# A change to a kernel

A Trainium2 kernel in raw Bass. Each change is traced through the code before it is run; then its result is given, and at the end why.

## The inputs

From the reference program:

~~~python
D_MODEL = 1024
BATCH = 1
SEQ = 256
DEPTH = 1
CHUNK = 64
N_META = 16
SB_BLOCK = 128
HEAD_DIM = 64
SB_HEADS = D_MODEL // 128
RW_HEADS = D_MODEL // 128
C_SB = SB_HEADS * HEAD_DIM
C_RW = RW_HEADS * HEAD_DIM
W_LORA = 64
A_LORA = 64
V_LORA = 32
G_LORA = 160
RW_COLS = 3 * C_RW + W_LORA + A_LORA + G_LORA
IN_COLS = 3 * C_SB + RW_COLS + 2 * D_MODEL
FFN_HIDDEN = ((8 * D_MODEL // 3 + 255) // 256) * 256
RMS_EPS = 1e-6
GN_EPS = 64e-5
GDN_HEADS = 4
GDN_DK = 128
GDN_DV = 128
HG_HEADS = 4
HG_DK = 128
HG_DV = 128
GDN_QK = GDN_HEADS * GDN_DK
GDN_V = GDN_HEADS * GDN_DV
HG_K = HG_HEADS * HG_DK
HG_V = HG_HEADS * HG_DV
D_MIX = GDN_V + HG_V
D_IN = 2 * GDN_QK + 2 * GDN_V + 2 * GDN_HEADS + 2 * HG_K + 2 * HG_V
CONV_K = 4
N_EXPERTS = 64
N_GROUPS = 8
TOPK_GROUPS = 4
TOP_K = 8
D_EXPERT = 256
D_SHARED = 256
ROUTE_SCALE = 2.5
MOE_BLOCK = 128
EPS = 1e-6
_drawn_inputs = setup_inputs
def setup_inputs(seed=0):
    out = dict(first_inputs(seed))
    for name, value in second_inputs(seed + 1).items():
        if name != "x":
            out[name + "_2"] = value
    return out
def setup_inputs(seed=0):
    import zlib
    import numpy as np
    out = dict(_drawn_inputs(seed))
    spreads = {}
    factors = {'ln_x_b': 2.996,
     'norm1_w_2': 4.291,
     'gdn_norm_w_2': 24.953,
     'hg_lb_2': 6.467,
     'hg_norm_w_2': 20.785,
     'final_norm_w_2': 8.74,
     'w_up': 2.712,
     'a0': 3.073,
     'norm2_w_2': 8.0,
     'router_bias_2': 6.68}
    for name, (base, spread) in spreads.items():
        noise = np.random.default_rng([zlib.crc32(name.encode()), seed]).standard_normal(out[name].shape)
        drawn = base * np.exp(spread * noise) if base else spread * noise
        out[name] = __import__('jax').numpy.asarray(drawn.astype(out[name].dtype))
    for name, factor in factors.items():
        out[name] = (out[name] * factor).astype(out[name].dtype)
    return out
~~~

## The kernel

This version passes the check below. Parts that the changes do not touch are left out, as marked.

~~~python
import numpy as np
import concourse.bass as bass
from concourse import mybir
from contextlib import ExitStack, nullcontext
F32 = mybir.dt.float32
F32R = mybir.dt.float32r
ALU = mybir.AluOpType
ACT = mybir.ActivationFunctionType
AX = mybir.AxisListType
P = 128
D = 1024
KD = D // P
# ... lines 13 to 15 left out
HEADS, DH = 8, 64
C = HEADS * DH
# ... lines 18 to 23 left out
T2 = SEQ
GH = 4
# ... lines 26 to 36 left out
    def __init__(self, nc, ctx, name, after=None):
        self.name = name
        self.sem = ctx.enter_context(nc.semaphore(name)) if after is None else after.sem
        self.first = self.value = 0 if after is None else after.value
    def count(self, n):
        return self.first + n
    def on(self, instruction, by=1):
        instruction.then_inc(self.sem, by)
        self.value += by
        return self.value
# ... lines 47 to 49 left out
    def take(self, *shape):
        n = int(np.prod(shape))
        view = self.view(self.at, *shape)
        self.at += n
        assert self.at <= self.end, (self.at, self.end)
        return view
# ... lines 56 to 77 left out
def build(nc, a, out):
    ctx = ExitStack()
    with ctx:
# ... lines 81 to 84 left out
        ring = ring_stack.enter_context(nc.sbuf_tensor("weight_ring", [P, RING, SLOT], F32))
# ... lines 86 to 92 left out
        bank = [ctx.enter_context(nc.psum_tensor(f"bank{i}", [P, 512], F32)) for i in range(8)]
# ... lines 94 to 96 left out
        ones = mem.take(P)
# ... lines 98 to 109 left out
        eps_rms, eps_gn, one_col = mem.take(1), mem.take(1), mem.take(1)
# ... lines 111 to 119 left out
        def param(name, i=0):
            if name in ROWS0:
                r = ROWS0[name][0] + i
                return vec0[:, r:r + 1]
            r = ROWS1[name][0] + i
            return vec1[:, r:r + 1]
        pe_s = Signal(nc, ctx, "tensor_done")
        act_s = Signal(nc, ctx, "scalar_done")
        dve_s = Signal(nc, ctx, "vector_done")
        pool_s = Signal(nc, ctx, "gpsimd_done")
# ... lines 130 to 133 left out
        V, S, G, T = nc.vector, nc.scalar, nc.gpsimd, nc.tensor
# ... lines 135 to 164 left out
        for n, (_, _, parts) in enumerate(plan):
# ... lines 166 to 218 left out
                def _(sp):
                    load_slots(sp, first_slot + n_slots + RING)
                    if "sp" in between:
                        between["sp"](sp)
# ... lines 223 to 265 left out
                    def _(pool):
                        between["pool"](pool)
# ... lines 268 to 342 left out
        def put_in(engine, m, psum):
            w = tiles[m][2]
            if m == 0:
                engine.wait_ge(s_x1rs.sem, 2)
            if m < 4:
                return V.scalar_tensor_tensor(out=qT[:, m, :], in0=psum, scalar=DH ** -0.5, in1=rstd1, op0=ALU.mult, op1=ALU.mult)
            dst = (kT[:, m - 4, 0:T1] if m < 8 else vT[:, m - 8, :] if m < 12
# ... lines 350 to 395 left out
        with nc.Block() as block:
# ... lines 397 to 450 left out
            def _(pool):
                def step(instruction):
                    pool.wait_ge(pool_s.sem, pool_s.on(instruction))
# ... lines 454 to 509 left out
            def _(pe):
                pe.wait_ge(pool_s.sem, 3)
# ... lines 512 to 532 left out
        with nc.Block() as block:
            @block.gpsimd
            def _(pool):
                pool_s.on(G.memset(v_tok[:, 2, :], 0.0))
            @block.tensor
            def _(pe):
                for i, n in enumerate(NT_TOK):
                    for j in range(CT):
                        t = T.transpose(bank[i][0:n, j * P:j * P + P], vT[:, j, i * P:i * P + n], ident)
                    pe_s.on(t)
            @block.vector
            def _(dve):
                dve.wait_ge(pool_s.sem, pool_s.value)
                for i, n in enumerate(NT_TOK):
                    dve.wait_ge(pe_s.sem, pe_s.value - 2 + i)
                    dve_s.on(V.tensor_copy(v_tok[0:n, i, :], bank[i][0:n, :]))
# ... lines 549 to 559 left out
        with nc.Block() as block:
            @block.tensor
            def _(pe):
# ... lines 563 to 570 left out
                def sums(h):
# ... lines 572 to 575 left out
                    for i in range(3):
                        c, q0, n = SEG[i]
                        m = T.matmul(bank[b][:, c:c + n], tri, sp_[h][:, c:c + n], start=True, stop=(i == 2))
                        for i2 in range(i + 1, 3):
                            c2, q2, n2 = SEG[i2]
                            o = c + q2 - q0
                            T.matmul(bank[b][:, o:o + n2], ones, sp_[h][:, c2:c2 + n2], start=False, stop=(i2 == 2))
# ... lines 583 to 599 left out
            def _(act):
                for h in range(HEADS):
                    act.wait_ge(s_abs.sem, h + 1)
                    s_exp.on(S.activation(sp_[h], sp_[h], ACT.Exp))
                for h in range(HEADS):
                    act.wait_ge(s_exp.sem, h + 1)
                    s_ln.on(S.activation(sp_[h], sp_[h], ACT.Ln, bias=one_col))
                for h in range(HEADS):
                    act.wait_ge(s_la.sem, h + 1)
                    s_att.on(S.activation(zm[h], zm[h], ACT.Exp))
# ... lines 610 to 636 left out
        MODC, ROUND = 512, 32
        s_ada = Signal(nc, ctx, "modulation_pieces_used")
        s_ada_row = Signal(nc, ctx, "modulation_rows_copied")
        s_ada_turn = Signal(nc, ctx, "modulation_rows_turned")
# ... lines 641 to 644 left out
        for n in range(3 * ROUND):
            i = (n % ROUND) % ADA_SLOTS[n // ROUND]
            ada_in_slot[i] += 16
            ada_arrived.append(ada_in_slot[i])
        def ada_load(sp, slots, n):
# ... lines 650 to 655 stand in the diff
            i, c, k = (n % ROUND) % len(slots), (n // KD) % 4, n % KD
            pe.wait_ge(ada_ready[i].sem, ada_arrived[n])
            for j in range(4):
                mm = T.matmul(rows[32 * j:32 * j + 32, c * P:c * P + P], csil[:, k, :].broadcast_to([P, 32]),
                              slots[i][:, j * P:j * P + P], start=(k == 0), stop=(k == KD - 1), skip_group_check=True)
            s_ada.on(mm)
        def ada_copy(act, slots, r, rows):
            act.wait_ge(s_ada.sem, ROUND * (r + 1))
            s_ada_row.on(S.activation(slots[0], rows[:, :], ACT.Copy))
        def ada_turn(pe, slots, r, turned):
            pe.wait_ge(s_ada_row.sem, r + 1)
            for c in range(4):
                t = T.transpose(turned[:, c * P:c * P + P], slots[0][:, c * P:c * P + P], ident)
            s_ada_turn.on(t)
        def ada_add(dve, r, turned):
            dve.wait_ge(s_ada_turn.sem, r + 1)
            c0 = ROWS1["b_ada_2"][0] + 16 * r
            s_mod.on(V.tensor_tensor(mod[:, 16 * r:16 * r + 16].rearrange("p (c j) -> p c j", j=4),
                                     turned[:, :].rearrange("p (c j r) -> p c j r", c=4, j=4)[:, :, :, 0],
                                     vec1[:, c0:c0 + 16].rearrange("p (c j) -> p c j", j=4), ALU.add))
# ... lines 676 to 689 left out
        ada_w = [mr.take(MODC) for _ in range(3)]
# ... lines 691 to 694 left out
        with nc.Block() as block:
            @block.sync
            def _(sp):
                for n in range(ROUND):
                    ada_load(sp, ada_w, n)
            @block.gpsimd
            def _(pool):
                for ap in (vS[:, :, 0:CH], vS[:, :, CH + T1:CH + T1P], Q2[:, :, NCH - 1, :, :], K2[:, :, NCH - 1, :, :]):
                    pool.wait_ge(pool_s.sem, pool_s.on(G.memset(ap, 0.0)))
            @block.vector
            def _(dve):
                for first, count, dst in ((0, 4, lambda j: sh[:, j, :]), (4, 4, lambda j: sh[:, 4 + j, :]),
# ... lines 707 to 714 left out
                    for j in range(count):
                        dve_s.on(V.scalar_tensor_tensor(out=dst(j), in0=diff[:, j, :], scalar=param("mu_rw", first + j),
                                                        in1=raw[:, first + j, 1:1 + T1], op0=ALU.mult, op1=ALU.add))
            @block.scalar
            def _(act):
                act.wait_ge(dve_s.sem, dve_s.value)
                act_s.on(S.activation(sh[0:64, 8, :], sh[0:64, 8, :], ACT.Tanh))
                n = act_s.on(S.activation(g_in, g_in, ACT.Sigmoid))
            @block.tensor
            def _(pe):
                for n in range(9):
                    ada_use(pe, ada_w, n, bank[7])
# ... lines 727 to 733 left out
                for n in range(9, 14):
                    ada_use(pe, ada_w, n, bank[7])
            @block.scalar
            def _(act):
                for m in range(CT):
                    act.wait_ge(pe_s.sem, pe_s.value - 7 + m)
                    act_s.on(S.activation(ld[:, m, 0:T1], bank[m][:, 0:T1], ACT.Sigmoid, bias=param("w0", m)))
                for m in range(CT):
                    act.wait_ge(pe_s.sem, pe_s.value - 3 + m)
                    act_s.on(S.activation(rate[:, m, :], bank[(4, 5, 6, 0)[m]][:, 0:T1], ACT.Sigmoid, bias=param("a0", m)))
            @block.vector
            def _(dve):
                dve.wait_ge(dve_s.sem, dve_s.value)
                for j in range(CT):
                    n = dve_s.on(V.tensor_scalar(kk[:, j, :], sh[:, 4 + j, :], param("k_k", j), None, ALU.mult))
# ... lines 749 to 759 left out
            def _(pe):
# ... lines 761 to 764 left out
                for n in range(14, ROUND):
                    ada_use(pe, ada_w, n, bank[7])
                ada_turn(pe, ada_w, 0, bank[6])
            @block.scalar
            def _(act):
                act.wait_ge(dve_s.sem, dve_s.value)
                act_s.on(S.activation(e_pos, c_sum, ACT.Exp))
                act_s.on(S.activation(e_neg, c_sum, ACT.Exp, scale=-1.0))
                act_s.on(S.activation(ld, ld, ACT.Exp))
            @block.vector
            def _(dve):
                exps = act_s.value
                rates = exps - 3
                for j in range(CT):
                    dve.wait_ge(pe_s.sem, pe_s.value - 3 + j)
                    n = dve_s.on(V.tensor_scalar(grow[:, j, :], bank[j][:, 0:T1], 1e-24, None, ALU.max))
            @block.scalar
            def _(act):
                act.wait_ge(dve_s.sem, dve_s.value)
                act.wait_ge(act_s.sem, act_s.on(S.activation(grow, grow, ACT.Ln)))
                act_s.on(S.activation(grow, grow, ACT.Exp, scale=-0.5))
            @block.vector
            def _(dve):
# ... lines 788 to 799 left out
                for dst, i, x, e in ((Q2, 0, kk, ld), (Q2, 1, sh[:, 0:4, :], e_pos), (K2, 0, rate, e_neg), (K2, 1, work, e_neg)):
                    dve_s.on(V.tensor_tensor(dst[:, :, 0:NCH - 1, i, :], chunks(x, NCH - 1), chunks(e, NCH - 1), ALU.mult))
                    dve.wait_ge(pool_s.sem, pool_s.value)
# ... lines 803 to 805 left out
            def _(act):
                ada_copy(act, ada_w, 0, bank[7])
# ... lines 808 to 858 left out
            def _(act):
                for ch in range(NCH):
                    act.wait_ge(pe_s.sem, pe0 + 2 * NCH + ch + 1)
                    for par in range(2):
                        act_s.on(S.activation(K2tok[:, ch * CT:ch * CT + CT, 64 * par:64 * par + 64],
                                              bank[4 + (2 * ch + par) % 4][:, 0:CT * 64].rearrange("p (a b) -> p a b", b=64), ACT.Copy))
        four = lambda b: b[:, 0:CT * CH].rearrange("p (a b) -> p a b", b=CH)
        group = lambda g: slice(CT * g, CT * g + CT)
        with nc.Block() as block:
            dve0, pe0, act0 = dve_s.value, pe_s.value, act_s.value
            @block.gpsimd
            def _(pool):
                for n in range(6):
                    for half in HALF:
                        pool.wait_ge(pool_s.sem, pool_s.on(G.tensor_copy(low2[half, n, :], lower[n][half, half])))
# ... lines 874 to 882 left out
            def _(act):
                for g in range(NCH):
                    act.wait_ge(pe_s.sem, pe0 + g + 1)
                    act_s.on(S.activation(L[:, group(g), :], four(bank[g]), ACT.Copy))
            @block.vector
            def _(dve):
                dve.wait_ge(pool_s.sem, pool_s.value)
# ... lines 890 to 903 left out
            def _(act):
                for g in range(NCH):
                    act.wait_ge(pe_s.sem, pe0 + NCH + g + 1)
                    act_s.on(S.activation(Xs[:, group(g), :], four(bank[g]), ACT.Copy))
# ... lines 908 to 917 left out
        updates = [sum(2 if keep_t[k] else 1 for k in range(i + 1)) for i in range(len(todo))]
# ... lines 919 to 969 left out
            def _(act):
                for i in range(len(todo)):
                    act.wait_ge(s_w.sem, i + 1)
                    if i >= 2:
                        act.wait_ge(s_xw.sem, i - 1)
                    s_wc.on(S.activation(WWs[:, i % 2], four(bank[i % 2]), ACT.Copy))
# ... lines 976 to 1115 left out
        dev, sq, gnr = mg.take(CT, T1), mg.take(CT, T1), mg.take(CT, T1)
# ... lines 1117 to 1119 left out
            def _(pe):
                for j in range(CT):
                    pe_s.on(T.matmul(bank[j][:, 0:T1], blk64, y_rw[:, j, :], start=True, stop=True))
                for j in range(CT):
                    pe_s.on(T.matmul(bank[4 + j][:, 0:T1], blk64, rk[:, j, :], start=True, stop=True))
# ... lines 1125 to 1145 left out
            def _(act):
                for j in range(CT):
                    act.wait_ge(pe_s.sem, pe0 + 8 + j + 1)
                    act_s.on(S.activation(gnr[:, j, :], bank[j][:, 0:T1], ACT.Ln, bias=eps_gn, scale=1.0 / DH))
                act.wait_ge(act_s.sem, act_s.value)
                act_s.on(S.activation(gnr, gnr, ACT.Exp, scale=-0.5))
# ... lines 1152 to 1216 left out
        def merge(engine, m, psum):
# ... lines 1218 to 1220 left out
            if m < 3 * KD:
                engine.wait_ge(act_s.sem, gates0 + j + 1)
# ... lines 1223 to 1225 left out
            engine.wait_ge(act_s.sem, gates0 + KD + j + 1)
            engine.wait_ge(s_mix.sem, s_mix.on(V.tensor_tensor(merged[:, j, :], psum, gates[:, KD + j, :], ALU.mult)))
            engine.wait_ge(dve_s.sem, parts0 + j + 1)
# ... lines 1229 to 1270 left out
        LOW = KD * T2 + 12 * (3 + T2) + 5 * GH * T2
# ... lines 1272 to 1279 left out
        gate_a, f_b, i_b, q_b, gate_b = (proj_b[:, i] for i in range(5))
        o_all = view(LOW, KD, T2)
# ... lines 1282 to 1310 left out
        s_x2lo = Signal(nc, ctx, "second_x_lo_ready", after=s_ryc)
        s_bahi = Signal(nc, ctx, "beta_gate_weights_split", after=s_st)
        s_strsq = Signal(nc, ctx, "stream_out_squares", after=s_state)
        s_stracc = Signal(nc, ctx, "stream_out_squares_added", after=s_lm)
# ... lines 1315 to 1318 left out
        block = ffn_stack.enter_context(nc.Block())
        @block.sync
        def _(sp):
            load_slots(sp, W_IN2 + RING)
# ... lines 1323 to 1412 left out
        def _(pool):
# ... lines 1414 to 1421 left out
            for j in range(1, KD):
                pool.wait_ge(s_strsq.sem, s_strsq.count(j + 1))
                if j > 1:
                    pool.wait_ge(s_stracc.sem, s_stracc.count(j - 1))
# ... lines 1426 to 1451 left out
        def second_norm_act(act):
# ... lines 1453 to 1460 left out
            act.wait_ge(pool_s.sem, pool_marks["eps"])
# ... lines 1462 to 1465 left out
        def put_in2(engine, m, psum):
            dst = raw2[:, m, 3:3 + T2] if m < 12 else proj_b[:, (m - 12) // 4, m % 4, :]
# ... lines 1468 to 1473 left out
        gcB = m2.take(GH, T2)
# ... lines 1475 to 1480 left out
        ada_w2 = [m2.take(MODC) for _ in range(6)]
# ... lines 1482 to 1484 left out
        two = lambda b: b[:, :].rearrange("p (a b) -> p a b", b=T2)
# ... lines 1486 to 1505 left out
        def front_pe(pe, m):
# ... lines 1507 to 1522 left out
            if m == 16:
                pe.wait_ge(s_stracc.sem, s_stracc.count(KD - 1))
# ... lines 1525 to 1541 left out
        def front_act(act, m):
# ... lines 1543 to 1549 left out
            if 8 <= m < 12:
                for j in (2 * m - 16, 2 * m - 15):
                    if j == 0:
                        act.wait_ge(s_x2lo.sem, s_x2lo.count(KD))
# ... lines 1554 to 1576 left out
        def front_dve(dve, m):
            if 3 <= m <= 18 and m % 3 == 0:
                p = m // 3 - 1
                if p == 0:
                    dve.wait_ge(pool_s.sem, pool_marks["pad"])
# ... lines 1582 to 1663 left out
        WW2 = m2b.take(2, 4, P)
# ... lines 1665 to 1680 left out
            def _(sp):
                for n in range(ROUND, ROUND + 22):
                    ada_load(sp, ada_w2, n)
# ... lines 1684 to 1739 left out
                dve.wait_ge(dve_s.sem, marks["cut"])
# ... lines 1741 to 1743 left out
            def _(pe):
                pe.wait_ge(dve_s.sem, marks["n2"])
                for q in range(2):
                    for i in range(4):
                        t = T.transpose(bank[q][:, i * P:i * P + P], X2[:, 4 * q + i, :], ident)
                    pe_s.on(t)
# ... lines 1750 to 1761 left out
            def _(act):
                for q in range(2):
                    act.wait_ge(pe_s.sem, marks["turned"] + q)
                    act.wait_ge(dve_s.sem, marks["lower", q])
                    act_s.on(S.activation(L2[:, 4 * q:4 * q + 4, :], pair(bank[q]), ACT.Copy))
            @block.gpsimd
            def _(pool):
                pool_s.on(G.memset(Tm2[0:64, :, 0:64], 0.0))
                pool.wait_ge(dve_s.sem, marks["cut"])
                pool.wait_ge(pe_s.sem, marks["turned"] + 1)
                pool_s.on(G.memset(X2, 0.0))
# ... lines 1773 to 1879 left out
        s_gate_p = Signal(nc, ctx, "branch_inputs_turned", after=s_far2c)
# ... lines 1881 to 1884 left out
        with nc.Block() as block:
            @block.sync
            def _(sp):
                for n in range(ROUND + 22, ROUND + 30):
                    ada_load(sp, ada_w2, n)
            def pieces(pe, at):
                for n in range(ROUND + 16 + at, ROUND + 18 + at):
                    ada_use(pe, ada_w2, n, bank[7])
            def turn(pe, q):
# ... lines 1894 to 1896 left out
                s_gate_p.on(t)
            def turned(act, q):
                act.wait_ge(s_gate_p.sem, s_gate_p.count(q + 1))
# ... lines 1900 to 1909 left out
            def _(pe):
                turn(pe, 0)
            @block.tensor
            def _(pe):
                pe.wait_ge(dve_s.sem, marks["rhs"])
                for h in range(GH):
                    mm = T.matmul(bank[0][:, h * P:h * P + P], X2[:, 2 * h, :], RR[:, h, :], start=True, stop=True)
                pe_s.on(mm)
            @block.scalar
            def _(act):
                act.wait_ge(pe_s.sem, pe_s.value)
                act_s.on(S.activation(vn[:, 0:4, :], pair(bank[0]), ACT.Copy))
                s_gate_a.on(S.activation(kB, f_b, ACT.Sigmoid, scale=-1.0))
                act.wait_ge(s_gate_a.sem, s_gate_a.count(1))
                s_gate_a.on(S.activation(f_b, f_b, ACT.Sigmoid))
            @block.tensor
            def _(pe):
                pieces(pe, 0)
# ... lines 1928 to 1935 left out
            def _(act):
                act.wait_ge(pe_s.sem, pe_s.value - 1)
                act_s.on(S.activation(S2, pair(bank[1]), ACT.Copy))
                s_gate_a.on(S.activation(q_sig, mats(q_b), ACT.Sigmoid))
                turned(act, 0)
            @block.tensor
            def _(pe):
                pieces(pe, 2)
# ... lines 1944 to 1949 left out
            def _(dve):
                dve.wait_ge(s_gate_a.sem, s_gate_a.count(2))
                for h in range(GH):
                    s_gate_d.on(V.tensor_scalar(f_b[:, h, :], f_b[:, h, :], lb1[:, h:h + 1], lb[:, h:h + 1], ALU.mult, ALU.add))
            @block.vector
            def _(dve):
                dve.wait_ge(pe_s.sem, pe_s.value)
                vt = vtok.rearrange("p (h c) t -> p h c t", c=2)
                dve.wait_ge(dve_s.sem, dve_s.on(V.tensor_tensor(RR, vt[:, :, 1, :], pair(bank[3]), ALU.subtract)))
                for h in range(GH):
                    dve_s.on(V.tensor_scalar(RR[:, h, :], RR[:, h, :], cols[:, 3, h:h + 1], None, ALU.mult))
            @block.tensor
            def _(pe):
                pieces(pe, 4)
                pe.wait_ge(dve_s.sem, dve_s.value)
                for h in range(GH):
                    mm = T.matmul(bank[4][:, h * P:h * P + P], X2[:, 2 * h + 1, :], RR[:, h, :], start=True, stop=True)
                pe_s.on(mm)
            @block.scalar
            def _(act):
                act.wait_ge(pe_s.sem, pe_s.value)
                act_s.on(S.activation(vn[:, 4:8, :], pair(bank[4]), ACT.Copy))
                act.wait_ge(s_gate_d.sem, s_gate_d.count(GH))
                s_gate_a.on(S.activation(f_b, f_b, ACT.Ln))
                turned(act, 1)
            @block.tensor
            def _(pe):
                pieces(pe, 6)
# ... lines 1978 to 1983 left out
            def _(pe):
                pe.wait_ge(s_gate_a.sem, s_gate_a.count(4))
                turn(pe, 1)
            @block.vector
            def _(dve):
                for h in range(GH):
                    s_gate_d.on(V.tensor_scalar(kB[:, h, :], kB[:, h, :], lb1[:, h:h + 1], None, ALU.mult))
                dve.wait_ge(s_gate_a.sem, s_gate_a.count(3))
                s_gate_d.on(V.tensor_tensor(mats(q_b), mats(q_b), q_sig, ALU.mult))
            @block.vector
            def _(dve):
# ... lines 1995 to 1997 left out
                dve_s.on(V.tensor_copy(ov[:, :, 1, :], pair(bank[5])))
                dve.wait_ge(s_gate_a.sem, s_gate_a.count(5))
# ... lines 2000 to 2042 stand in the diff
        Kb = [mh.take(GH * T2) for _ in range(2)]
        acc = mh2.take(2 * GH, P)
        masked, summed = mh.take(2 * GH, B32), mh.take(2 * GH, B32)
        cross_e, cross_k, cross_q = mh2.take(2, GH, P), mh2.take(GH, P), mh2.take(GH, P)
        by_head = lambda ap: ap.rearrange("p (h t) -> p h t", h=GH)
        low2 = Memory(second_kept, 0, KD * T2 + 12 * (3 + T2))
        cross = low2.take(GH, P)
# ... lines 2050 to 2072 stand in the diff
        s_a = Signal(nc, ctx, "level_products")
        s_m = Signal(nc, ctx, "level_masked")
        s_acc = Signal(nc, ctx, "level_added")
        s_far = Signal(nc, ctx, "far_blocks_copied", after=s_xw)
        LEVELS = (6, 5, 4, 3, 2, 1, 0)
        NEAR = 2
        blocks = lambda ap, m, at, w: ap[:, m * P + at:m * P + at + w]
# ... lines 2080 to 2086 stand in the diff
                def halves(ap, n):
                    return ap.rearrange("p (k i t) -> p k i t", i=2, t=1 << n)
                def exponents(t):
# ... lines 2090 to 2096 left out
                def operands(t):
# ... lines 2098 to 2101 left out
                    s_qk.on(V.tensor_tensor(halves(Qb[t % 2], n)[:, :, 1, :], halves(flat(q_b), n)[:, :, 1, :], halves(E[t % 2], n)[:, :, 1, :],
                                            ALU.mult))
                    s_qk.on(V.tensor_tensor(halves(Kb[t % 2], n)[:, :, 0, :], halves(flat(kB), n)[:, :, 0, :], halves(E[t % 2], n)[:, :, 0, :],
                                            ALU.mult))
                def mask(t):
                    r = 0 if t is None else t - NEAR + 1
                    dve.wait_ge(s_a.sem, 1 if t is None else t + 3)
                    if r >= 2:
                        dve.wait_ge(s_acc.sem, r - 1)
                    near_bank = bank[3 if t is None else 2 + t % 2]
# ... lines 2112 to 2121 stand in the diff
                s_qk.on(V.tensor_tensor(cross_q, q_b[:, :, P:T2], cross_e[:, 1], ALU.mult))
                mask(None)
                for t in range(1, 7):
                    if t + 1 < 7:
                        exponents(t + 1)
# ... lines 2127 to 2132 stand in the diff
                for j in range(P // B32):
                    rows = slice(B32 * j, B32 * j + B32)
                    s_acc.on(V.tensor_tensor(acc[rows, :, rows], summed[rows], masked[rows], ALU.add))
                ada_add(dve, 2, bank[0])
# ... lines 2137 to 2139 left out
                                                op0=ALU.add, op1=ALU.mult))
            @block.scalar
            def _(act):
# ... lines 2143 to 2153 stand in the diff
                s_far.on(S.activation(cross, pair(bank[4]), ACT.Copy))
                decays(3)
                act.wait_ge(s_a.sem, 4)
                for h in (0, 64):
                    s_far.on(S.activation(acc[h:h + B32, :, h + B32:h + 64],
                                          bank[1][h:h + B32, 0:2 * GH * B32].rearrange("p (m c) -> p m c", c=B32), ACT.Copy))
                for t in range(4, 7):
                    decays(t)
                ada_copy(act, ada_w2, 2, bank[5])
# ... lines 2163 to 2168 stand in the diff
                        pool.wait_ge(s_acc.sem, r - 1)
                    s_acc.on(G.tensor_tensor(summed, summed, masked, ALU.add))
            @block.tensor
            def _(pe):
# ... lines 2173 to 2176 left out
                                          start=True, stop=True)
                    s_a.on(mm)
                def pieces(i):
# ... lines 2180 to 2187 stand in the diff
                pe.wait_ge(s_qk.sem, 4)
# ... lines 2189 to 2194 stand in the diff
                    for h in (0, 64):
                        mm = T.matmul(bank[1][h:h + B32, m * B32:m * B32 + B32], blocks(Kb[1], m, h, B32), blocks(Qb[1], m, h + B32, B32),
                                      start=True, stop=True)
                s_a.on(mm)
                pieces(2)
                for t in range(NEAR, 7):
# ... lines 2201 to 2203 left out
                    near_products(Kb[t % 2], Qb[t % 2], bank[2 + t % 2])
                    pieces(t + 1)
                pe.wait_ge(s_far.sem, s_far.count(4))
                pe.wait_ge(s_acc.sem, 8)
                for h in range(GH):
                    o = (h % 2) * T2
                    T.matmul(bank[6 + h // 2][:, o:o + P], itok[:, 2 * h, :], acc[:, 2 * h, :], start=True, stop=True)
                    T.matmul(bank[6 + h // 2][:, o + P:o + T2], itok[:, 2 * h, :], cross[:, h, :], start=True, stop=False)
                    mm = T.matmul(bank[6 + h // 2][:, o + P:o + T2], itok[:, 2 * h + 1, :], acc[:, 2 * h + 1, :], start=False, stop=True)
                s_a.on(mm)
                ada_turn(pe, ada_w2, 2, bank[0])
            @block.scalar
            def _(act):
                act.wait_ge(s_a.sem, 10)
                for q in range(2):
                    act_s.on(S.activation(oB[:, 2 * q:2 * q + 2, :], two(bank[6 + q]), ACT.Copy))
        late_gate, late_rs = o_all[:, GH:2 * GH, :], E[0][:, 0:T2]
# ... lines 2221 to 2224 left out
        def late_norm_act(act):
            act.wait_ge(pe_s.sem, marks["late sum"])
            s_lnhi.on(S.activation(late_rs, bank[7][:, 0:T2], ACT.Ln, bias=eps_rms, scale=1.0 / C))
            act.wait_ge(s_lnhi.sem, s_lnhi.count(2))
            s_lnhi.on(S.activation(late_rs, late_rs, ACT.Exp, scale=-0.5))
# ... lines 2230 to 2232 left out
        def late_norm_dve(dve):
# ... lines 2234 to 2241 left out
            for h in range(GH):
                s_lngate.on(V.scalar_tensor_tensor(out=late_gate[:, h, :], in0=late_gate[:, h, :], scalar=param("hg_norm_w_2", h), in1=late_rs,
# ... lines 2244 to 2247 left out
        def mixer_out(engine, m, psum):
# ... lines 2249 to 2252 left out
        take = lambda name, shape, dt: ctx.enter_context(nc.sbuf_tensor(name, shape, dt))
# ... lines 2254 to 2323 left out
        def load_piece(sp, k):
# ... lines 2325 to 2333 left out
            if k >= EXPERT_LOADS:
                kind, into = loads[k][0], raw_w[:, k % RAW, :]
                if kind == "stream":
                    sp.wait_ge(s_str_out.sem, s_str_out.count(64))
# ... lines 2338 to 2366 left out
        def router_tables(pool):
            pool_s.on(G.iota(count_row, [[1, P]], base=1, channel_multiplier=0, allow_small_or_imprecise_dtypes=True))
            pool_s.on(G.iota(token_id, [[1, T2]], base=0, channel_multiplier=0, allow_small_or_imprecise_dtypes=True))
            pool_s.on(G.iota(slot_id, [[1, 1]], base=1, channel_multiplier=1, allow_small_or_imprecise_dtypes=True))
            for half in HALF:
                pool.wait_ge(pool_s.sem, pool_s.value)
                pool_s.on(G.iota(slot_id64[half], [[1, 1]], base=1, channel_multiplier=1, allow_small_or_imprecise_dtypes=True))
            pool.wait_ge(pool_s.sem, pool_s.value)
            pool_s.on(G.memset(gb, 1.0))
            for j in range(1, KD - 1):
# ... lines 2377 to 2379 left out
                s_acc3.on(G.tensor_tensor(squares3[:, 0, :], squares3[:, 0, :], squares3[:, j, :], ALU.add))
        def stream_squares(act, m):
# ... lines 2382 to 2385 left out
            if m == KD - 1:
                act.wait_ge(s_sum3.sem, s_sum3.count(1))
                act.wait_ge(s_rs3.sem, s_rs3.count(1))
                s_rs3.on(S.activation(rs3, bank[0][:, 0:T2], ACT.Sqrt, bias=eps_rms, scale=1.0 / D))
        def stream_sum(pe, m):
            if m == KD - 1:
                pe.wait_ge(s_acc3.sem, s_acc3.count(KD - 2))
                T.matmul(bank[0][:, 0:T2], ones, squares3[:, 0, :], start=True, stop=False)
                pe.wait_ge(s_sq3.sem, s_sq3.count(KD))
                s_sum3.on(T.matmul(bank[0][:, 0:T2], ones, squares3[:, KD - 1, :], start=False, stop=True))
# ... lines 2396 to 2399 left out
        with nc.Block() as block:
            @block.vector
            def _(dve):
                marks["late squares"] = dve_s.on(V.tensor_tensor(wsq, oB, oB, ALU.mult))
            @block.scalar
            def _(act):
                s_lnhi.on(S.activation(out2_hi[:, 0:GH, :], o_all[:, 0:GH, :], ACT.Copy))
            @block.vector
            def _(dve):
                dve.wait_ge(s_lnhi.sem, s_lnhi.count(1))
                s_olo.on(V.tensor_tensor(out2_lo[:, 0:GH, :], o_all[:, 0:GH, :], out2_hi[:, 0:GH, :].bitcast(F32), ALU.subtract), GH)
            @block.tensor
            def _(pe):
                pe.wait_ge(dve_s.sem, marks["late squares"])
                for h in range(GH):
                    mm = T.matmul(bank[7][:, 0:T2], ones, wsq[:, h, :], start=(h == 0), stop=(h == GH - 1))
                marks["late sum"] = pe_s.on(mm)
# ... lines 2417 to 2471 left out
        s_got_lo = Signal(nc, ctx, "gathered_lo_ready")
        s_got_p = Signal(nc, ctx, "gathered_pair_ready")
# ... lines 2474 to 2482 stand in the diff
        tail_x = piece_at(EXPERT_LOADS % RAW).take(2, D)
        gate_row = piece_at((EXPERT_LOADS + 1) % RAW).take(D)
# ... lines 2485 to 2490 left out
        with nc.Block() as block:
            dve0 = dve_s.value
            @block.sync
            def _(sp):
                sp.wait_ge(s_ids.sem, 1)
                sp.wait_ge(s_xt.sem, 4)
                for k in range(4, len(loads)):
                    if k == 5:
                        sp.wait_ge(s_str_out.sem, s_str_out.count(64))
# ... lines 2500 to 2503 left out
            def _(pool):
                pool.wait_ge(pool_s.sem, pool_s.on(G.memset(lt8, 1.0)))
                pool_s.on(G.affine_select(out=lt8, in_=lt8, compare_op=ALU.is_gt, fill=0.0, base=0,
# ... lines 2507 to 2529 left out
            def _(pe):
                def product(e, t):
                    n = t if e == 0 else 4 + 6 * (e - 1) + t
                    pe.wait_ge(s_lo.sem, n + 1 if e == 0 else n)
                    if e == 0:
                        pe.wait_ge(s_xlo.sem, 4)
                        pe.wait_ge(s_str_c.sem, s_str_c.count(5))
                    elif e == 1 and t == 0:
                        pe.wait_ge(s_silu.sem, 1)
                    elif t == 0:
# ... lines 2540 to 2564 left out
                def gather(i, q):
# ... lines 2566 to 2572 left out
                    elif q == 1 and i >= 1:
# ... lines 2574 to 2671 left out
                for c in range(2):
                    if c == 1:
                        pe.wait_ge(s_str_c.sem, s_str_c.count(3))
# ... lines 2675 to 2723 left out
            def _(act):
# ... lines 2725 to 2744 left out
                def sigmoid(e):
# ... lines 2746 to 2748 left out
                    S.activation(esig, bank[4][:, :], ACT.Sigmoid).then_inc(s_esig.sem, 1)
# ... lines 2750 to 2767 left out
                for c in range(2):
                    S.activation(scores[:, c, :], bank[6 + c][:, 0:NE], ACT.Sigmoid).then_inc(s_scores.sem, 1)
# ... lines 2770 to 2778 left out
                act.wait_ge(s_str_t.sem, s_str_t.count(1))
                s_str_c.on(S.activation(gate_rows[0:KD, :], bank[7][0:KD, 3 * P:4 * P], ACT.Copy))
                for half in range(2):
                    act.wait_ge(s_str_t.sem, s_str_t.count(half + 2))
                    s_str_c.on(S.activation(stream_row[:, half * 512:half * 512 + 512], bank[4 + half][:, :], ACT.Copy))
                for half in range(2):
                    act.wait_ge(s_str_t.sem, s_str_t.count(half + 4))
                    s_str_c.on(S.activation(chosen_row[half].rearrange("p a t -> p (a t)"), bank[4 + half][:, :], ACT.Copy))
                act.wait_ge(s_str_c.sem, s_str_c.count(5))
# ... lines 2788 to 2799 left out
                for i in range(STEPS):
# ... lines 2801 to 2812 left out
                    S.activation(act_m, bank[6][:, 0:FE].rearrange("p (f t) -> p f t", f=2), ACT.Sigmoid).then_inc(s_one_sig.sem, 1)
# ... lines 2814 to 2820 left out
                    S.activation(act_p, bank[4][:, 0:FE].rearrange("p (f t) -> p f t", f=2), ACT.Sigmoid).then_inc(s_pair_sig.sem, 1)
# ... lines 2822 to 2845 left out
            def _(dve):
# ... lines 2847 to 2877 left out
                def spreads(i):
                    if i == 0:
                        dve.wait_ge(s_str_out.sem, s_str_out.count(64))
# ... lines 2881 to 2923 left out
                dve.wait_ge(pool_s.sem, pool_s.value)
# ... lines 2925 to 3058 left out
            def _(sp):
                for c in range(2):
                    sp.wait_ge(s_last.sem, tail_at["out"][c])
                    stored.on(sp.dma_start(out[0, c * P:c * P + P, :], tail_x[:, c, :]), 16)
                sp.wait_ge(stored.sem, stored.value)
# ... lines 3064 to 3082 left out
~~~

## The check

Each version is built for the chip and then run in the instruction-level simulator with its race detector on. The run must end, and the outputs must be finite and agree with the reference within bounds. A version can fail by a data race, a semaphore race, a deadlock, NaN or inf, wrong values, a read of memory that it has not written, or a refusal by the build. The simulator fills memory that was never written with NaN and refuses most reads of bytes that still belong to an earlier tile. The race detector takes semaphore waits and drains, with what follows from them, as order. Queue order serves between TensorE's matmuls and transposes, except in the row-tile case below; on another engine it does not order a compute instruction's write after an earlier compute instruction's read, whatever the distance. It also counts as data races, when nothing orders them, two engines on one PSUM bank and 32-partition quadrant, reads included; two matmuls from different row tiles of one tiling mode into one bank and quadrant; and two Pool instructions in which different Q7 cores both read or both write the same 16 partitions, the cores being counted from each operand's start partition. A wait on an engine's compute instruction covers its earlier compute instructions. Most reads of SBUF or PSUM bytes last written under another tensor's name are refused, padding included.

## Change 1, to the kernel above

~~~diff
--- before.py
+++ after.py
@@ -650,6 +650,8 @@
             i = (n % ROUND) % len(slots)
             if n % ROUND >= len(slots):
                 sp.wait_ge(s_ada.sem, n - len(slots) + 1)
+            elif n >= 2 * ROUND:
+                sp.wait_ge(s_ada.sem, max(u for u in range(ROUND, 2 * ROUND) if (u % ROUND) % len(slots) == i) + 1)
             cb, k = n // KD, n % KD
             ada_ready[i].on(sp.dma_start(slots[i], a["w_ada_2"][0][k * P:k * P + P, cb * MODC:cb * MODC + MODC]), 16)
         def ada_use(pe, slots, n, rows):
@@ -2000,43 +2002,6 @@
                 for h in range(GH):
                     s_gate_d.on(V.tensor_tensor_scan(bcum[:, h, :], reset128, f_b[:, h, :], 0.0, ALU.mult, ALU.add))
         oAh = oA.rearrange("p (h c) t -> p h (c t)", c=2)
-        def gated_norm(o, sq, norm, gate, gain, dst, per_head, beside={}):
-            with nc.Block() as block:
-                @block.vector
-                def _(dve):
-                    dve_s.on(V.tensor_tensor(sq, o, o, ALU.mult))
-                @block.tensor
-                def _(pe):
-                    pe.wait_ge(dve_s.sem, dve_s.value)
-                    for h in range(GH):
-                        if per_head:
-                            mm = T.matmul(bank[h // 2][:, (h % 2) * T2:(h % 2) * T2 + T2], ones, sq[:, h, :], start=True, stop=True)
-                        else:
-                            mm = T.matmul(bank[0][:, 0:T2], ones, sq[:, h, :], start=(h == 0), stop=(h == GH - 1))
-                    pe_s.on(mm)
-                @block.scalar
-                def _(act):
-                    act_s.on(S.activation(dst, gate, ACT.Sigmoid))
-                    act.wait_ge(pe_s.sem, pe_s.value)
-                    if per_head:
-                        for q in range(2):
-                            act_s.on(S.activation(norm[:, 2 * q:2 * q + 2, :], two(bank[q]), ACT.Ln, bias=eps_rms, scale=1.0 / P))
-                    else:
-                        act_s.on(S.activation(norm[:, 0, :], bank[0][:, 0:T2], ACT.Ln, bias=eps_rms, scale=1.0 / C))
-                    n = GH if per_head else 1
-                    act.wait_ge(act_s.sem, act_s.value)
-                    act_s.on(S.activation(norm[:, 0:n, :], norm[:, 0:n, :], ACT.Exp, scale=-0.5))
-                @block.vector
-                def _(dve):
-                    dve.wait_ge(act_s.sem, act_s.value)
-                    for h in range(GH):
-                        dve_s.on(V.scalar_tensor_tensor(out=sq[:, h, :], in0=o[:, h, :], scalar=gain(h), in1=norm[:, h if per_head else 0, :],
-                                                        op0=ALU.mult, op1=ALU.mult))
-                    dve.wait_ge(dve_s.sem, dve_s.on(V.tensor_tensor(dst, dst, gate, ALU.mult)))
-                    dve_s.on(V.tensor_tensor(dst, dst, sq, ALU.mult))
-                for engine in ("sync", "tensor", "scalar", "vector", "gpsimd"):
-                    if engine in beside:
-                        {"sync": block.sync, "tensor": block.tensor, "scalar": block.scalar, "vector": block.vector, "gpsimd": block.gpsimd}[engine](beside[engine])
         mh, mh2 = Memory(m2b.tensor, 0, AT_LATE), Memory(m2.tensor, 0, MIX2)
         E = [mh2.take(GH * T2) for _ in range(2)]
         Qb = [mh.take(GH * T2) for _ in range(2)]
@@ -2050,23 +2015,13 @@
         oB = low2.take(GH, T2)
         wsq = low2.take(GH, T2)
         flat = lambda ap: ap.rearrange("p h t -> p (h t)")
-        def clear_operands(pool):
-            for ap in Qb + Kb + [acc]:
-                pool.wait_ge(pool_s.sem, pool_s.on(G.memset(ap, 0.0)))
-        def rest_of_round(sp):
-            for n in range(ROUND + 30, 2 * ROUND):
-                ada_load(sp, ada_w2, n)
-            sp.wait_ge(s_ada_turn.sem, 2)
-            for n in range(2 * ROUND, 2 * ROUND + 6):
-                ada_load(sp, ada_w2, n)
-        def end_of_round(pe):
-            for n in range(ROUND + 24, 2 * ROUND):
-                ada_use(pe, ada_w2, n, bank[7])
-            ada_turn(pe, ada_w2, 1, bank[6])
-        gated_norm(oAh, WW2.rearrange("p a b c -> p (a b c)").rearrange("p (h t) -> p h t", h=GH), gcB, gate_a,
-                   lambda h: param("gdn_norm_w_2"), o_all[:, 0:GH, :], True,
-                   beside={"sync": rest_of_round, "tensor": end_of_round, "scalar": lambda act: ada_copy(act, ada_w2, 1, bank[7]),
-                           "vector": lambda dve: ada_add(dve, 1, bank[6]), "gpsimd": clear_operands})
+        ada_row1 = [mh.take(MODC)]
+        oA_sq = WW2.rearrange("p a b c -> p (a b c)").rearrange("p (h t) -> p h t", h=GH)
+        first_out = o_all[:, 0:GH, :]
+        s_ng_act = Signal(nc, ctx, "first_branch_norm_functions", after=s_strsq)
+        s_ng_dve = Signal(nc, ctx, "first_branch_norm_steps", after=s_stracc)
+        s_ng_pe = Signal(nc, ctx, "first_branch_square_sums", after=s_x2lo)
+        s_clear = Signal(nc, ctx, "level_operands_cleared", after=s_gate_p)
         s_e = Signal(nc, ctx, "level_exponents")
         s_ee = Signal(nc, ctx, "level_decays")
         s_qk = Signal(nc, ctx, "level_operands")
@@ -2080,7 +2035,7 @@
         with nc.Block() as block:
             @block.sync
             def _(sp):
-                for n in range(2 * ROUND + 6, 3 * ROUND):
+                for n in range(ROUND + 30, 3 * ROUND):
                     ada_load(sp, ada_w2, n)
             @block.vector
             def _(dve):
@@ -2112,10 +2067,19 @@
                     s_m.on(V.tensor_tensor(summed if t is None else masked,
                                            near_bank[:, 0:2 * GH * B32].rearrange("p (m c) -> p m c", c=B32),
                                            near[:, 0 if t is None else LEVELS[t] + 1, :].unsqueeze(1).broadcast_to([P, 2 * GH, B32]), ALU.mult))
+                def first_norm():
+                    dve.wait_ge(s_ng_act.sem, s_ng_act.count(4))
+                    for h in range(GH):
+                        s_ng_dve.on(V.scalar_tensor_tensor(out=oA_sq[:, h, :], in0=oAh[:, h, :], scalar=param("gdn_norm_w_2"), in1=wsq[:, h, :],
+                                                           op0=ALU.mult, op1=ALU.mult))
+                    dve.wait_ge(s_ng_dve.sem, s_ng_dve.count(2 + GH))
+                    s_ng_dve.on(V.tensor_tensor(first_out, first_out, oA_sq, ALU.mult))
+                s_ng_dve.on(V.tensor_tensor(oA_sq, oAh, oAh, ALU.mult))
                 exponents(0)
                 last = bcum[:, :, P - 1:P].broadcast_to([P, GH, P])
                 s_e.on(V.tensor_tensor(cross_e[:, 0], last, bcum[:, :, 0:P], ALU.subtract))
                 exponents(1)
+                dve.wait_ge(s_clear.sem, s_clear.count(5))
                 operands(0)
                 dve.wait_ge(s_ee.sem, 3)
                 s_qk.on(V.tensor_tensor(cross_k, kB[:, :, 0:P], cross_e[:, 0], ALU.mult))
@@ -2127,6 +2091,12 @@
                     operands(t)
                     if t > NEAR:
                         mask(t - 1)
+                    if t == 1:
+                        dve.wait_ge(s_ng_act.sem, s_ng_act.count(1))
+                        s_ng_dve.on(V.tensor_tensor(first_out, first_out, gate_a, ALU.mult))
+                        ada_add(dve, 1, bank[6])
+                    if t == 2:
+                        first_norm()
                 mask(6)
                 dve.wait_ge(s_acc.sem, 4)
                 dve.wait_ge(s_m.sem, 6)
@@ -2143,11 +2113,18 @@
                 def decays(t):
                     act.wait_ge(s_e.sem, 2 * t + 3 if t else 2)
                     s_ee.on(S.activation(E[t % 2], E[t % 2], ACT.Exp))
+                s_ng_act.on(S.activation(first_out, gate_a, ACT.Sigmoid))
                 decays(0)
                 s_ee.on(S.activation(cross_e[:, 1], bcum[:, :, P:T2], ACT.Exp))
                 act.wait_ge(s_e.sem, 3)
                 s_ee.on(S.activation(cross_e[:, 0], cross_e[:, 0], ACT.Exp))
                 decays(1)
+                act.wait_ge(s_ng_pe.sem, s_ng_pe.count(1))
+                for q in range(2):
+                    s_ng_act.on(S.activation(wsq[:, 2 * q:2 * q + 2, :], two(bank[q]), ACT.Ln, bias=eps_rms, scale=1.0 / P))
+                act.wait_ge(s_ng_act.sem, s_ng_act.count(3))
+                s_ng_act.on(S.activation(wsq, wsq, ACT.Exp, scale=-0.5))
+                ada_copy(act, ada_row1, 1, bank[7])
                 decays(2)
                 act.wait_ge(s_a.sem, 3)
                 s_far.on(S.activation(acc[0:64, :, 64:P], bank[0][0:64, :].rearrange("p (m c) -> p m c", c=64), ACT.Copy))
@@ -2163,6 +2140,8 @@
                 act_s.on(S.activation(o_all[:, GH:2 * GH, :], gate_b, ACT.Sigmoid))
             @block.gpsimd
             def _(pool):
+                for ap in Qb + Kb + [acc]:
+                    s_clear.on(G.memset(ap, 0.0))
                 for r in range(1, 5):
                     pool.wait_ge(s_m.sem, r + 1)
                     if r >= 2:
@@ -2180,8 +2159,14 @@
                     for n in range(2 * ROUND + 4 * i, 2 * ROUND + 4 * i + 4):
                         ada_use(pe, ada_w2, n, bank[5])
                 near_products(flat(kB), flat(q_b), bank[3])
-                pieces(0)
+                pe.wait_ge(s_ng_dve.sem, s_ng_dve.count(1))
+                for h in range(GH):
+                    mm = T.matmul(bank[h // 2][:, (h % 2) * T2:(h % 2) * T2 + T2], ones, oA_sq[:, h, :], start=True, stop=True)
+                s_ng_pe.on(mm)
+                for n in range(ROUND + 24, 2 * ROUND):
+                    ada_use(pe, ada_w2, n, bank[7])
                 pe.wait_ge(s_qk.sem, 2)
+                pe.wait_ge(s_ng_act.sem, s_ng_act.count(3))
                 for m in range(2 * GH):
                     mm = T.matmul(bank[0][0:64, m * 64:m * 64 + 64], blocks(Kb[0], m, 0, 64), blocks(Qb[0], m, 64, 64), start=True, stop=True)
                 s_a.on(mm)
@@ -2189,6 +2174,8 @@
                 for h in range(GH):
                     mm = T.matmul(bank[4][:, h * P:h * P + P], cross_k[:, h, :], cross_q[:, h, :], start=True, stop=True)
                 s_a.on(mm)
+                ada_turn(pe, ada_row1, 1, bank[6])
+                pieces(0)
                 pieces(1)
                 pe.wait_ge(s_qk.sem, 6)
                 for m in range(2 * GH):
@@ -2474,9 +2461,9 @@
         s_put = Signal(nc, ctx, "put_steps")
         s_yhi = Signal(nc, ctx, "out_hi_ready")
         s_ylo = Signal(nc, ctx, "out_lo_ready")
-        s_str_t = Signal(nc, ctx, "stream_turned", after=s_x2lo)
-        s_str_c = Signal(nc, ctx, "stream_copied", after=s_strsq)
-        s_str_out = Signal(nc, ctx, "stream_stored", after=s_stracc)
+        s_str_t = Signal(nc, ctx, "stream_turned", after=s_ng_pe)
+        s_str_c = Signal(nc, ctx, "stream_copied", after=s_ng_act)
+        s_str_out = Signal(nc, ctx, "stream_stored", after=s_ng_dve)
         s_left = Signal(nc, ctx, "sums_left_half", after=s_lngate)
         s_last = Signal(nc, ctx, "last_steps", after=s_lnhi)
         s_last_sq = Signal(nc, ctx, "last_squares", after=s_olo)
~~~

### Trace

Step 1, the hunks in order.
- `ada_load`: a new `elif` wait on `s_ada` for n >= 64 with n % 32 < len(slots).
- `gated_norm` is removed (sq in WW2, norm in gcB, banks 0 and 1).
- `clear_operands`, `rest_of_round`, `end_of_round` and their block are removed. New are `ada_row1` (512 floats of `mh`), `oA_sq`, `first_out`, and the signals `s_ng_act`, `s_ng_dve`, `s_ng_pe`, `s_clear` on reused semaphores.
- Sync: one loop over n = 62..95.
- Vector: square, wait for the clears, gate product, `ada_add(1)`, `first_norm`.
- Scalar: Sigmoid, two Ln, Exp, `ada_copy` from bank 7.
- Pool: five memsets on `s_clear`.
- Tensor: square sums into banks 0 and 1, pieces 56..63 into bank 7, a turn into bank 6, `pieces(0)` moved later.
- `s_str_t`, `s_str_c`, `s_str_out` are rechained.

Step 2, loads. The previous block uses pieces 48..55, so `s_ada` enters at 56, and 54..61 are loaded. n=62 (30 % 6 = slot 0) waits for 57, the use of 56, which is slot 0's last one. n=63 waits for 58. For n=64, slot 0, the max is u=62, wait 63. n=65: u=63, wait 64. n=66..69: u=58..61, waits 59..62. n=70 waits for 65, the use of 64. n=95 (31 % 6 = 1) waits for 90, the use of 89 (25 % 6 = 1). Each overwrite follows its slot's last read, and that read waited for the earlier DMA, so a slot never has two loads sharing a count.

Step 3: was the removed wait on `s_ada_turn` 2 needed? It guarded slot 0, into which the round's rows were copied. They now go to `ada_row1`, which no DMA writes. `pe.wait_ge(s_ada_row.sem, r + 1)` orders the turn after that copy.

Step 4, semaphore counts. `s_ng_act`: Sigmoid 1, Ln 2 and 3, Exp 4. Exp waits for count(3), `first_norm` for count(4). `s_ng_dve`: square 1, gate product 2, four head steps 3..6, and the last product waits for count(2 + GH) = 6. `s_ng_pe` rises once. `s_clear` rises five times (two Qb, two Kb, acc) and is waited at count(5). The tail signals now start from the ends of the new ones, so their bases include the new increments. `s_strsq`, `s_stracc` and `s_x2lo` finished in earlier blocks. Does another unseen signal still start from one of these four old names? Definitions near lines 2221-2224 are left out; the printed lines show no such clash.

Step 5: is there a cycle? Scalar: Sigmoid, decays(0), cross exponentials, decays(1), all fed by Vector's steps before its waits. Then it waits for the square sums; Tensor needs only `s_ng_dve` 1, Vector's first instruction. Tensor then runs 56..63, with loads from Sync as in step 2. `ada_copy` waits for `s_ada` 64, which follows. Tensor next needs `s_qk` 2 and `s_ng_act` 3; operands(0) needs Pool's memsets and decays(0). The cross product needs `s_qk` 4, issued before Vector's loop. Then the turn needs `s_ada_row` 2, from Scalar. Vector at t == 1 waits for that turn, with exponents(2) already issued. No circle closes there. At t=2 Vector needs decays(2), which follows `ada_copy`, and then Exp, already issued.

Step 6, banks. Bank 0 takes the square sums of heads 0 and 1; Scalar reads it with Ln; Tensor overwrites [0:64] after `pe.wait_ge(s_ng_act.sem, s_ng_act.count(3))`. Bank 1's next write is later on the same queue. Bank 7 is read by `ada_copy` after 64, and Tensor moves to bank 5. In bank 7 pieces 56..63 are c=3, k=0..7; the start clears bits only, after the other column groups have ended, as the Trainium skill's PSUM page describes. Bank 6 is turned into, then read by `ada_add(1)`. The final products write bank 6 after `pe.wait_ge(s_acc.sem, 8)`, whose last increments come from Vector after `ada_add(1)`. Bank 3's first product and its mask keep their waits.

Step 7, SBUF hazards. `first_norm` overwrites `oA_sq`, which Tensor read: Tensor's sums raise `s_ng_pe`, Scalar waits for it before Ln, and Vector waits for Exp. The first square is ordered through the same chain. `first_out`: Scalar's Sigmoid, wait 1, product in place, then wait 6. Exp works on `wsq` in place after count(3).

Step 8, clears. Qb and Kb are first written by operands(0), after `s_clear` 5. Kb[1] and Qb[1] come later on Vector. acc is first written by Scalar after `s_a` 3, which follows Tensor's wait on `s_qk` 2 and so the clears. The five memsets start at the same partition and touch separate buffers, so each Q7 core keeps its own partitions.

Step 9: does new placement collide? `mh` holds Qb 0..2048, Kb ..4096, masked and summed ..4608, `ada_row1` 4608..5120. The old block cleared Qb, Kb and acc beside WW2's use, so WW2 is clear of those. Whether WW2 or oA meets masked, summed or `ada_row1` depends on AT_LATE and left-out takes. E, at `m2` 0..2048, is now written while oA is live; oA's place is left out. `low2` gives cross 0..512, oB 512..1536, `wsq` 1536..2560, inside the old stream and raw2 area (5156 floats). `proj_b`, which holds gate_a and q_b, appears to begin past it; bcum's place is unseen. The norm buffer was moved off gcB, which agrees with `cross_e` lying over it.

Step 10, operands. Ln reads one PSUM bank and writes [P, 2, 256] fp32; all Vector operands are SBUF fp32 except `ada_add`'s single PSUM input. `ada_copy` writes [P, 512] from a bank whose four column groups and all partitions are filled. Pool touches only SBUF.

Step 11, weighing. Every printed dependency has a wait. The riskiest new access is the `first_norm` overwrite of `oA_sq` and its read of `wsq`, closed by `dve.wait_ge(s_ng_act.sem, s_ng_act.count(4))`. The remaining doubt is unseen placement of oA, WW2 and bcum, and an unseen signal chained to `s_gate_p`. The forecast is a pass.

Verdict before the run: it passes the check (chance of passing: 80 in 100).

### Result

The version passed the check.

## Why change 1 passed

A near version failed with a data race:

~~~text
RaceCondition: Single-core race (core 0)
WRITE(mixer2_memory_7514) without proper synchronization with prior op WRITE(mixer2_memory_7514) that updates modulation_slot0 to 272, but this WRITE only waited on modulation_slot0 >= 256. Both are SDMA packets (numbered per (queue, engine) ring, over the whole run, in the order their producers registered them): prior is packets on HWDGE queue of SP (qSPDynamicHW) engines 0,1,2,3,4,5,6,7,8,9,10,11,12,13,14,15 (#143 on engine 0); current is packets on HWDGE queue of SP (qSPDynamicHW) engines 0,1,2,3,4,5,6,7,8,9,10,11,12,13,14,15 (#145 on engine 0): same ring (engine 0), but no packet from #143 [cut]
[cut]
~~~

From that version to this one:

~~~diff
--- before.py
+++ after.py
@@ -651,4 +651,6 @@
             if n % ROUND >= len(slots):
                 sp.wait_ge(s_ada.sem, n - len(slots) + 1)
+            elif n >= 2 * ROUND:
+                sp.wait_ge(s_ada.sem, max(u for u in range(ROUND, 2 * ROUND) if (u % ROUND) % len(slots) == i) + 1)
             cb, k = n // KD, n % KD
             ada_ready[i].on(sp.dma_start(slots[i], a["w_ada_2"][0][k * P:k * P + P, cb * MODC:cb * MODC + MODC]), 16)
~~~

The easiest place to break is the round change in `ada_load`. The loop is now `for n in range(ROUND + 30, 3 * ROUND)`, so Sync goes from piece 63 straight to 64. The removed `rest_of_round` had `sp.wait_ge(s_ada_turn.sem, 2)` between them. At n = 64, `n % ROUND` is 0, so `if n % ROUND >= len(slots)` gives no wait.

The new `elif` supplies it. For slot 0 the last piece of the middle round is u = 62, so the load waits for `s_ada` 63. The use of 62 has then ended, and it had waited for that piece's DMA through `ada_arrived`.

The near version lacks only this `elif`, and its message fits. Slot 0 takes 11 loads in round 0 with three slots, which is 176. Six more in round 1 (32, 38, 44, 50, 56, 62) give 272. The prior write is therefore piece 62. The 256 already waited on is piece 56, known through the wait of 57. The current write is likely piece 64, two packets later (#143, #145).

The rule is in the message, and the Trainium skill's DMA page agrees: two DMA writes of the same bytes are not ordered by sharing one queue, and only the full completion count, not a part of it, shows that data landed.

On a chip. No chip run of this version is shown, and a pass in the simulator leaves that open.

The trace in hindsight. The forecast was right. Step 2 decided it: it ran n = 62 to 70 and 95, found 63 as the wait for n = 64, and gave the reason that the message confirms, that the slot's last read had itself waited for the earlier DMA. Step 3 dealt with the removed `s_ada_turn` wait as far as the rows' place goes. Step 11 ranked the `oA_sq` overwrite as riskiest, though the near version broke at the slot reload. Step 9 rested on left-out placements (oA, WW2, bcum, AT_LATE) and step 4 on unseen signal definitions. The pass settles those doubts for this checker.

To carry over. When separate load loops over a slot ring are merged across a round boundary and a wait between them goes, check the first load into each slot of the new round: it needs a wait that covers completion of that slot's previous DMA, since the queue gives no such order.
